# A change to a kernel

A Trainium2 kernel in Tile for eight cores. Each change is traced through the code before it is run; then its result is given, and at the end why.

## The inputs

From the reference program:

~~~python
D_MODEL = 1024
BATCH = 1
SEQ = 256
DEPTH = 1
MEM_LEN = 256
D_RNN = D_MODEL
LRU_HEADS = 16
LRU_HEAD_DIM = D_RNN // LRU_HEADS
LRU_CONV = 4
LRU_C = 8.0
D_CONV = D_MODEL
CONF_KERNEL = 31
N_BRANCH = 2
D_IN = 2 * D_RNN + 2 * D_CONV + N_BRANCH * D_MODEL
XA_HEADS = 4
XA_HEAD_DIM = D_MODEL // XA_HEADS
N_EXPERTS = 32
TOP_K = 4
D_EXPERT = D_MODEL
SWIGLU_ALPHA = 1.702
SWIGLU_LIMIT = 7.0
MOE_BLOCK = 256
NORM_EPS = 1e-5
kernel_name = "hybrid_rglru_conformer_xattn_moe_encoder"
~~~

The reference program's inputs, by name, type and shape, before any split over the cores:

~~~text
x: bfloat16 [1, 256, 1024]
mem: bfloat16 [1, 256, 1024]
norm_mix_g: bfloat16 [1, 1024]
w_in: bfloat16 [1, 1024, 6144]
b_branch_gate: bfloat16 [1, 2, 1024]
lru_conv_w: bfloat16 [1, 4, 1024]
lru_conv_b: bfloat16 [1, 1024]
lru_w_a: bfloat16 [1, 2, 16, 64, 64]
lru_b_a: bfloat16 [1, 2, 1024]
lru_w_i: bfloat16 [1, 2, 16, 64, 64]
lru_b_i: bfloat16 [1, 2, 1024]
lru_lambda: bfloat16 [1, 2, 1024]
w_rnn_out: bfloat16 [1, 1024, 1024]
conf_dw_w: bfloat16 [1, 31, 1024]
conf_dw_b: bfloat16 [1, 1024]
conf_ln_g: bfloat16 [1, 1024]
conf_ln_b: bfloat16 [1, 1024]
w_conf_out: bfloat16 [1, 1024, 1024]
w_out: bfloat16 [1, 1024, 1024]
norm_xa_g: bfloat16 [1, 1024]
norm_mem_g: bfloat16 [1, 1024]
xa_w_q: bfloat16 [1, 1024, 1024]
xa_w_kv: bfloat16 [1, 1024, 2048]
xa_w_o: bfloat16 [1, 1024, 1024]
norm_ffn_g: bfloat16 [1, 1024]
router_w: bfloat16 [1, 1024, 32]
router_b: bfloat16 [1, 32]
exp_w_up: bfloat16 [1, 32, 1024, 2048]
exp_b_up: bfloat16 [1, 32, 2048]
exp_w_down: bfloat16 [1, 32, 1024, 1024]
exp_b_down: bfloat16 [1, 32, 1024]
final_norm_g: bfloat16 [1024]
~~~

## The kernel

This version passes the check below. Parts that the changes do not touch are left out, as marked.

~~~python
import concourse.bass as bass
from concourse import mybir
BF = mybir.dt.bfloat16
F32 = mybir.dt.float32
I32 = mybir.dt.int32
AF = mybir.ActivationFunctionType
ALU = mybir.AluOpType
AX = mybir.AxisListType
ALL = ("core_a", "core_b", "hbm")
RG = [list(range(8))]
EPS = 1e-5
DEBUG = ""
NRING = 6
SLOT = 4096
NTMP = 12
CAP = 64
DEPTH = 4
def input_shard_spec():
    col = (None, None, ALL)
    return {
        "b_branch_gate": col,
        "lru_conv_w": col,
        "lru_conv_b": (None, ALL),
        "lru_w_a": (None, None, ALL, None, None),
        "lru_b_a": col,
# ... lines 26 to 46 left out
def kernel(tc, ins, outs):
    nc = tc.nc
    V, S, G, T = nc.vector, nc.scalar, nc.gpsimd, nc.tensor
    out = outs[0]
    def dep(a, b):
        tc.add_manual_dep(
            a.ins, b.ins.name,
            mybir.DependencyInfo(mybir.DependencyClass.Sync, mybir.DependencyReason.DATA),
            reason="bounded load queue")
    with tc.sbuf_pool(name="cst", bufs=1) as cp, tc.sbuf_pool(name="tmp", bufs=NTMP) as tp, tc.sbuf_pool(name="big", bufs=1) as bp:
        names = [0]
        def sb(shape, dt=F32, pool=cp):
            names[0] += 1
            return pool.tile(shape, dt, name=f"t{names[0]}")
        def tmp(shape, dt=F32):
            return tp.tile(shape, dt, name="tmp")
        def at(off, shape, dt=BF):
            names[0] += 1
            return bp.tile(shape, dt, name=f"b{names[0]}", offset=int(off))
        M1 = [i * SLOT for i in range(9)]
        M2 = [(9 + i) * SLOT for i in range(7)]
        M3 = [(16 + i) * SLOT for i in range(4)]
        RS = [(20 + i) * SLOT for i in range(NRING)]
        st_sb, stg = sb([128, 4]), sb([128, 8, 4])
        yr, yrg = sb([128, 512], BF), at(M3[0], [128, 8, 512])
        sl, slg = [sb([128, 256], BF) for _ in range(2)], [at(M3[2 + a], [128, 8, 256]) for a in range(2)]
        x2p, x2g = [sb([128, 97]) for _ in range(2)], [sb([128, 8, 97]) for _ in range(2)]
        part, rec = sb([128, 2, 1024], BF), sb([128, 8, 2, 128], BF)
        x3p, x3g = sb([128, 130]), sb([128, 8, 130])
        mgo, x1p, oo = ([sb([128, w], d) for _ in range(2)] for w, d in ((256, BF), (129, F32), (256, BF)))
        ident = sb([128, 128], BF)
        G.memset(ident[:], 0.0)
        G.affine_select(out=ident[:], in_=ident[:], compare_op=ALU.not_equal, fill=1.0, base=0,
                        pattern=[[-1, 128]], channel_multiplier=1)
        mhalf = sb([128, 4])
        V.memset(mhalf[:], -0.5)
        pid = nc.sync.partition_id()
        xt = at(M1[3], [128, 2, 1024])
        nc.sync.dma_start(out=xt[:], in_=ins["x"][0].rearrange("(a p) f -> p a f", p=128))
        R1, R2 = sb([64, 128], BF), sb([32, 128], BF)
        V.memset(R1[32:64, :], 0.0)
        V.memset(R2[:], 0.0)
        row = {}
        n = 0
        for nm, ap, cnt, eng in (
            ("dw", ins["conf_dw_w"][0], 31, 1),
            ("gmix", ins["norm_mix_g"][0].rearrange("(k p) -> k p", p=128), 8, 1),
            ("cw", ins["lru_conv_w"][0], 4, 1), ("cb", ins["lru_conv_b"][:, :], 1, 1),
            ("ba", ins["lru_b_a"][0], 2, 0), ("bi", ins["lru_b_i"][0], 2, 0), ("lam", ins["lru_lambda"][0], 2, 0),
            ("db", ins["conf_dw_b"][:, :], 1, 0), ("lg", ins["conf_ln_g"][:, :], 1, 0),
            ("lb", ins["conf_ln_b"][:, :], 1, 0), ("bg", ins["b_branch_gate"][0], 2, 0),
            ("gxa", ins["norm_xa_g"][:, :], 1, 0), ("gff", ins["norm_ffn_g"][:, :], 1, 0),
            ("gmem", ins["norm_mem_g"][0].rearrange("(k p) -> k p", p=128), 8, 0),
        ):
            if nm == "ba":
                n = 64
            row[nm] = (n, cnt, ap)
            if eng:
                S.dma_start(out=R1[n:n + cnt, :], in_=ap)
            n += cnt
        S.activation(sb([128, 1])[:], mhalf[:, 0:1], AF.Tanh)
        def small(*nms):
            for nm in nms:
                n, c, ap = row[nm]
                nc.sync.dma_start(out=R2[n - 64:n - 64 + c, :], in_=ap)
        wbd = at(M1[6] + 8960, [128, 4, 128])
        G.memset(wbd[:], 0.0)
        def gatew(gi, nm):
            for h in range(2):
                nc.sync.dma_start(
                    out=wbd[h * 64:(h + 1) * 64, gi:gi + 2, h * 64:(h + 1) * 64],
                    in_=ins[nm][0, :, h].rearrange("z i j -> i z j"))
        wi = at(M1[0], [128, 6, 8, 128])
        wv_in = ins["w_in"][0].rearrange("(k p) (s f) -> p s k f", p=128, s=6)
        def load_wi(s):
            nc.sync.dma_start(out=wi[:, s], in_=wv_in[:, s, :, bass.ds(pid * 128, 128)])
        load_wi(3)
        load_wi(2)
        gatew(0, "lru_w_a")
        load_wi(0)
        gatew(2, "lru_w_i")
        small("ba", "bi")
        load_wi(1)
        small("lam", "db", "lg")
        load_wi(4)
        small("lb", "bg")
        load_wi(5)
        small("gmem", "gxa", "gff")
        pidv = nc.vector.partition_id()
        memt = at(M2[0], [128, 2, 1024])
        nc.sync.dma_start(out=memt[:], in_=ins["mem"][0].rearrange("(a p) f -> p a f", p=128))
        def colw(nm, off):
            t = at(off, [128, 8, 128])
            nc.sync.dma_start(out=t[:], in_=ins[nm][0].rearrange("(k p) f -> p k f", p=128))
            return t
        rw, rbr, fgr, bup, bdn = sb([128, 32], BF), sb([1, 32], BF), sb([1, 128], BF), sb([64, 128], BF), sb([4, 1024], BF)
# ... lines 143 to 146 left out
        nc.sync.dma_start(out=wk[:], in_=kvv[:, :, bass.ds((pid // 2) * 256, 256)])
        nc.sync.dma_start(out=rbr[:], in_=ins["router_b"][:, :])
        nc.sync.dma_start(out=wv[:], in_=kvv[:, :, bass.ds(pid * 128 + 1024, 128)])
        nc.sync.dma_start(out=fgr[:], in_=ins["final_norm_g"][:].rearrange("(o f) -> o f", o=1))
        wcf = colw("w_conf_out", M2[3] + 2048)
        nc.sync.dma_start(out=bup[:], in_=ins["exp_b_up"][0].rearrange("e (f p) -> (e f) p", p=128))
        wout = colw("w_out", M2[4])
        nc.sync.dma_start(out=bdn[:], in_=ins["exp_b_down"][0])
        nc.sync.dma_start(out=wq[:], in_=ins["xa_w_q"][0].rearrange("(k p) f -> p k f", p=128))
        wo = colw("xa_w_o", M2[4] + 2048)
        prev = []
        order = RS + [M2[0], M2[1], M2[2], M1[5], M1[8]] + M3 + [M2[3], M1[0], M1[1], M2[5], M2[6], M1[2], M1[3], M1[4], M2[4], M1[6], M1[7]]
        cnt = [0]
        def wtile():
            cnt[0] += 1
            return at(order[(cnt[0] - 1) % len(order)], [128, 2, 1024])
        def stream(t, src):
            for h in range(2):
                d = nc.sync.dma_start(out=t[:, h], in_=src[h])
                if len(prev) >= DEPTH:
                    dep(d, prev[-DEPTH])
                prev.append(d)
# ... lines 169 to 180 left out
        def stream_to(n_):
            while done[0] < min(n_, len(srcs)):
                t = wtile()
                kind, e, src = srcs[done[0]]
                stream(t, src)
                bank[kind][e].append(t)
                done[0] += 1
        def used():
            freed[0] += 1
            stream_to(freed[0] + len(order))
# ... lines 191 to 195 left out
        G.affine_select(out=tri[:], in_=tri[:], compare_op=ALU.is_ge, fill=0.0, base=0,
                        pattern=[[1, 128]], channel_multiplier=-1)
# ... lines 198 to 211 left out
        sem = list(cc.sems)
        def split(dst, src):
            S.copy(dst[:, 0], src)
            V.tensor_tensor(dst[:, 1], src, dst[:, 0], op=ALU.subtract)
        def gather(dst, src):
            s = sem.pop()
            nd = len(dst.shape)
            inc = cc.remote_dma_broadcast_einops(dst[:], src[:], remote_sem=s, repeat="R p f -> S p R f")
            cc.wait_inc(s, inc, acquire=[dst[:]])
        def pow_m05(dst, src, n_):
            G.tensor_tensor(dst, src, mhalf[:, 0:n_], op=ALU.pow)
        def rstd_of(ss, n_=2):
            t = sb([128, n_])
            r = sb([128, n_])
            V.tensor_scalar(t[:], ss, 1.0 / 1024, EPS, op0=ALU.mult, op1=ALU.add)
            pow_m05(r[:], t[:], n_)
            return r
# ... lines 229 to 231 left out
        def ps(shape, dt=F32):
            return pp.tile(shape, dt, name="ps")
        def mm(o, l, r, i, n_):
            T.matmul(o, l, r, start=(i == 0), stop=(i == n_ - 1))
        wrm = sb([128, 512], BF)
        V.memset(wrm[:], 0.0)
        pw = ps([128, 512])
        for _ in range(14):
            T.matmul(pw[:], wrm[:, 0:128], wrm[:], start=True, stop=True)
        vec = sb([128, 96])
        pv = ps([128, 64], BF)
        T.transpose(pv[:, 0:64], R1[:], ident[0:64, 0:64])
        V.tensor_copy(vec[:, 0:64], pv[:, 0:64])
        def vc(nm, i=0, w=1):
            return vec[:, row[nm][0] + i:row[nm][0] + i + w]
        hvec = sb([128, 96])
        def hv(nm, i=0, w=1):
            return hvec[:, row[nm][0] + i:row[nm][0] + i + w]
        vecb, hident, dg = sb([128, 64], BF), sb([128, 128], BF), at(M1[6], [128, 35, 128])
        sp, ch, nch = sb([128, 2]), sb([128, 2]), sb([128, 2])
        bro, rwf = sb([128, 160]), sb([128, 32])
        rb, fg = bro[:, 0:32], bro[:, 32:160]
        def prep_vectors():
            V.tensor_scalar(hident[:], ident[:], 0.5, None, op0=ALU.mult)
            V.tensor_copy(vecb[:], vec[:, 0:64])
            for j in range(16):
                S.activation(dg[:, j], hident[:], AF.Copy, scale=vc("dw", j))
            G.tensor_tensor(dg[:, 16:31], hident[:].unsqueeze(1).to_broadcast([128, 15, 128]),
                            vecb[:, 16:31].unsqueeze(2).to_broadcast([128, 15, 128]), op=ALU.mult)
            V.tensor_tensor(dg[:, 31:35], identf[:].unsqueeze(1).to_broadcast([128, 4, 128]),
                            vc("cw", 0, 4).unsqueeze(2).to_broadcast([128, 4, 128]), op=ALU.mult)
        def prep_lambda():
            pv2 = ps([128, 32], BF)
            T.transpose(pv2[:], R2[:], ident[0:32, 0:32])
            V.tensor_copy(vec[:, 64:96], pv2[:])
            V.tensor_scalar(hvec[:], vec[:], 0.5, None, op0=ALU.mult)
            u0, u1, u2, u3 = sb([128, 2]), sb([128, 2]), sb([128, 2]), sb([128, 2])
            V.tensor_scalar(u0[:], vc("lam", 0, 2), -1.0, None, op0=ALU.mult)
            V.tensor_tensor(u0[:], u0[:], vc("lam", 0, 2), op=ALU.max)
            S.activation(u1[:], u0[:], AF.Exp, scale=-1.0)
            V.tensor_scalar(u2[:], u1[:], 1.0, None, op0=ALU.add)
            S.activation(u3[:], u2[:], AF.Ln)
            V.tensor_scalar(u0[:], u2[:], -1.0, None, op0=ALU.add)
            V.tensor_tensor(u0[:], u1[:], u0[:], op=ALU.subtract)
            V.reciprocal(u2[:], u2[:])
            V.tensor_tensor(u0[:], u0[:], u2[:], op=ALU.mult)
            V.tensor_tensor(u3[:], u3[:], u0[:], op=ALU.add)
            V.tensor_scalar(u0[:], vc("lam", 0, 2), -1.0, 0.0, op0=ALU.mult, op1=ALU.max)
            V.tensor_tensor(sp[:], u0[:], u3[:], op=ALU.add)
            V.tensor_scalar(ch[:], sp[:], -4.0, None, op0=ALU.mult)
            V.tensor_scalar(nch[:], sp[:], 4.0, None, op0=ALU.mult)
        def prep_rows():
            pb = ps([128, 160])
            T.matmul(pb[:, 0:32], onesb[0:1, :], rbr[:], start=True, stop=True)
            T.matmul(pb[:, 32:160], onesb[0:1, :], fgr[:], start=True, stop=True)
            V.tensor_copy(bro[:], pb[:])
            V.tensor_copy(rwf[:], rw[:])
        def norm_stats(src):
            ss = sb([128, 2])
            junk, jv = tmp([128, 1024], BF), tmp([128, 1024], BF)
            V.tensor_tensor_reduce(out=jv[:], in0=src[:, 1], in1=src[:, 1], scale=1.0, scalar=0.0, op0=ALU.mult, op1=ALU.add, accum_out=ss[:, 1:2])
            S.activation(junk[:], src[:, 0], AF.Square, accum_out=ss[:, 0:1])
            return ss
        def norm_T(src, q, gname, o):
            p = ps([128, 4, 256], BF)
            for k in range(4):
                for a in range(2):
                    T.transpose(p[:, k, a * 128:(a + 1) * 128], src[:, a, (q * 4 + k) * 128:(q * 4 + k + 1) * 128], ident[:])
            return p
        def norm_split(p, ks, gname, o):
            for k in ks:
                for q in range(2):
                    S.activation(o[:, q * 4 + k, 0], p[q][:, k], AF.Copy, scale=vc(gname, q * 4 + k))
                for q in range(2):
                    kk = q * 4 + k
                    V.scalar_tensor_tensor(o[:, kk, 1], p[q][:, k], vc(gname, kk), o[:, kk, 0], op0=ALU.mult, op1=ALU.subtract)
        def bcast_rows(cols):
            w = cols.shape[1]
            p = ps([128, w * 128])
            for j in range(w):
                T.matmul(p[:, j * 128:(j + 1) * 128], cols[:, j:j + 1].to_broadcast([128, 128]), identf[:], start=True, stop=True)
            return p
        ET = mybir.EngineType
        order_cm = tc.manual_schedule(engines={ET.PE, ET.DVE, ET.Activation})
        order_cm.__enter__()
        ssx = norm_stats(xt)
        hT = at(M1[4], [128, 8, 2, 256])
        ph = [norm_T(xt, q, "gmix", hT) for q in range(2)]
        pwm = ps([128, 512])
        for _ in range(4):
            T.matmul(pwm[:], wrm[:, 0:128], wrm[:], start=True, stop=True)
        norm_split(ph, range(4), "gmix", hT)
        rx = rstd_of(ssx[:])
        rbc = sb([128, 256])
        korder = [(q * 4 + k, h) for k in range(4) for q in range(2) for h in range(2)]
        def zacc(p, s, lo=0, hi=16):
            for i in range(lo, hi):
                k, h = korder[i]
                mm(p[:], wi[:, s, k], hT[:, k, h], i, 16)
        def zout(p):
            o = tmp([128, 256])
            V.tensor_tensor(o[:], p[:], rbc[:], op=ALU.mult)
            return o
        pzg = ps([128, 256])
        zacc(pzg, 3)
        prb = bcast_rows(rx)
        S.copy(rbc[:], prb[:])
        prep_vectors()
        zg = zout(pzg)
        pzv = ps([128, 256])
        zacc(pzv, 2)
        thg = tmp([128, 256])
        S.activation(thg[:], zg[:], AF.Tanh, scale=0.5)
        zv = zout(pzv)
        pzr = ps([128, 256])
        zacc(pzr, 0)
        vf = tmp([128, 256])
        V.scalar_tensor_tensor(vf[:], thg[:], 1.0, zv[:], op0=ALU.add, op1=ALU.mult)
        split(vpad[:, :, 15:271], vf[:])
        zr = zout(pzr)
        split(xpad[:, :, 2:258], zr[:])
        pc, pxc = ps([128, 256]), ps([128, 256])
        xc, xcs = sb([128, 256]), sb([128, 2, 256], BF)
        pr, pi = ps([128, 2, 256]), ps([128, 2, 256])
        def conv(lo, hi):
            for j in range(lo, hi):
                mm(pc[:], dg[:, j // 2], vpad[:, j % 2, j // 2:j // 2 + 256], j, 62)
        conv(0, 16)
        for i in range(8):
            mm(pxc[:], dg[:, 31 + i // 2], xpad[:, i % 2, i // 2:i // 2 + 256], i, 8)
        V.tensor_scalar(xc[:], pxc[:], vc("cb"), None, op0=ALU.add)
        split(xcs, xc[:])
        conv(16, 26)
        for pz, w0 in ((pr, 0), (pi, 2)):
            for z in range(2):
                for q in range(2):
                    mm(pz[:, z], wbd[:, w0 + z], xcs[:, q], q, 2)
        conv(26, 32)
        prep_lambda()
        conv(32, 62)
        ssm = norm_stats(memt)
        thr, thi = tmp([128, 2, 256]), tmp([128, 2, 256])
        av, qv = tmp([128, 2, 256]), tmp([128, 2, 256])
        for z in range(2):
            S.activation(thr[:, z], pr[:, z], AF.Tanh, scale=0.5, bias=hv("ba", z))
        for z in range(2):
            S.activation(av[:, z], thr[:, z], AF.Exp, scale=ch[:, z:z + 1], bias=ch[:, z:z + 1])
        for z in range(2):
            S.activation(qv[:, z], thr[:, z], AF.Tanh, scale=nch[:, z:z + 1], bias=nch[:, z:z + 1])
        for z in range(2):
            S.activation(thi[:, z], pi[:, z], AF.Tanh, scale=0.5, bias=hv("bi", z))
        a2, uu = tmp([128, 2, 256]), tmp([128, 2, 256])
        G.tensor_tensor(a2[:], av[:], av[:], op=ALU.mult)
        for z in range(2):
            V.scalar_tensor_tensor(uu[:, z], thi[:, z], 1.0, xc[:], op0=ALU.add, op1=ALU.mult)
        V.scalar_tensor_tensor(a2[:], a2[:], 1.0, qv[:], op0=ALU.add, op1=ALU.mult)
        c2 = sb([128, 2, 256])
        V.tensor_scalar(c2[:, 0], pc[:], vc("db"), None, op0=ALU.add)
        S.activation(c2[:, 1], c2[:, 0], AF.Square)
        S.activation(a2[:], a2[:], AF.Sqrt)
        pzgr = ps([128, 256])
        zacc(pzgr, 1, 0, 8)
        pst = ps([128, 4])
        for a in range(2):
            for q in range(2):
                T.matmul(pst[:, 2 * q + a:2 * q + a + 1], c2[:, q, a * 128:(a + 1) * 128], onesf[:, 0:1], start=True, stop=True)
        zacc(pzgr, 1, 8, 16)
        V.tensor_copy(st_sb[:], pst[:])
        gather(stg, st_sb)
        V.scalar_tensor_tensor(uu[:], uu[:], 0.5, a2[:], op0=ALU.mult, op1=ALU.mult)
        hf, hb = tmp([128, 256]), tmp([128, 258])
        V.tensor_tensor_scan(hf[:], av[:, 0], uu[:, 0], 0.0, op0=ALU.mult, op1=ALU.add)
        zgr = zout(pzgr)
        V.tensor_tensor_scan(hb[:, 256:0:-1], av[:, 1, ::-1], uu[:, 1, ::-1], 0.0, op0=ALU.mult, op1=ALU.add)
        sg, tg, ge = tmp([128, 256]), tmp([128, 256]), tmp([128, 256])
        S.activation(sg[:], zgr[:], AF.Square)
        G.tensor_tensor(hf[:], hf[:], hb[:, 1:257], op=ALU.add)
        V.tensor_scalar(sg[:], sg[:], 0.044715, 1.0, op0=ALU.mult, op1=ALU.add)
        V.tensor_tensor(sg[:], sg[:], zgr[:], op=ALU.mult)
        S.activation(tg[:], sg[:], AF.Tanh, scale=0.7978845608028654)
        tg0, tg1 = sb([128, 256]), sb([128, 256])
        pz0, pz1 = ps([128, 256]), ps([128, 256])
        zacc(pz0, 4)
        zacc(pz1, 5)
        tot = sb([128, 4])
        V.tensor_reduce(tot[:], stg[:].rearrange("p r s -> p s r"), axis=AX.X, op=ALU.add)
        mv, ab = sb([128, 4]), sb([128, 4])
        V.tensor_scalar(mv[:], tot[:], 1.0 / 1024, None, op0=ALU.mult)
        mq = sb([128, 2])
        V.scalar_tensor_tensor(ge[:], tg[:], 1.0, zgr[:], op0=ALU.add, op1=ALU.mult)
        V.tensor_tensor(mq[:], mv[:, 0:2], mv[:, 0:2], op=ALU.mult)
        V.tensor_tensor(mq[:], mv[:, 2:4], mq[:], op=ALU.subtract)
        V.tensor_scalar(mq[:], mq[:], 0.0, EPS, op0=ALU.max, op1=ALU.add)
        pow_m05(ab[:, 0:2], mq[:], 2)
        V.scalar_tensor_tensor(hf[:], ge[:], 0.5, hf[:], op0=ALU.mult, op1=ALU.mult)
        split(yr[:].rearrange("p (h t) -> p h t", h=2), hf[:])
        V.scalar_tensor_tensor(ab[:, 2:4], mv[:, 0:2], -1.0, ab[:, 0:2], op0=ALU.mult, op1=ALU.mult)
        gather(yrg, yr)
        pab = bcast_rows(ab)
        z0 = zout(pz0)
        S.activation(tg0[:], z0[:], AF.Tanh, scale=0.5, bias=hv("bg", 0))
        H = [slice(a * 128, (a + 1) * 128) for a in range(2)]
        cn, thn = tmp([128, 256]), tmp([128, 256])
        V.tensor_tensor(cn[:], c2[:, 0], pab[:, 0:256], op=ALU.mult)
        V.tensor_tensor(cn[:], cn[:], pab[:, 256:512], op=ALU.add)
        S.activation(thn[:], cn[:], AF.Tanh, scale=hv("lg"), bias=hv("lb"))
        V.tensor_scalar(cn[:], cn[:], hv("lg"), hv("lb"), op0=ALU.mult, op1=ALU.add)
        for a in range(2):
            V.scalar_tensor_tensor(cn[:, H[a]], thn[:, H[a]], 1.0, cn[:, H[a]], op0=ALU.add, op1=ALU.mult)
            split(sl[a][:].rearrange("p (h t) -> p h t", h=2), cn[:, H[a]])
            gather(slg[a], sl[a])
        z1 = zout(pz1)
        S.activation(tg1[:], z1[:], AF.Tanh, scale=0.5, bias=hv("bg", 1))
        mT = at(M2[1], [128, 8, 2, 256])
        pm = [norm_T(memt, q, "gmem", mT) for q in range(2)]
        mr = rstd_of(ssm[:])
        norm_split(pm, (0, 1), "gmem", mT)
        def mm2(o, w, x, a=None):
            for k in range(16):
                c = (k % 2) * 256 if a is None else (k % 2) * 128
                mm(o[:], w[:, k // 2], x[:, k // 2, c:c + (256 if a is None else 128)], k, 16)
        pya = ps([128, 256])
        mm2(pya, wrnn, yrg)
        V.scalar_tensor_tensor(tg0[:], tg0[:], 1.0, pya[:], op0=ALU.add, op1=ALU.mult)
        xo = sb([128, 2, 128], BF)
        V.tensor_copy(xo[:], xt[:, :, bass.ds(pidv * 128, 128)])
        pxo = ps([128, 256], BF)
        for a in range(2):
            T.transpose(pxo[:, H[a]], xo[:, a], ident[:])
        xT = sb([128, 256])
        S.copy(xT[:], pxo[:])
        mbc = bcast_rows(mr)
        cc_cm.__exit__(None, None, None)
        mg, og = ([at(M + a * SLOT, [128, 8, 256]) for a in range(2)] for M in (M1[0], M1[6]))
        x1g = [at(M1[2] + a * 4128, [128, 8, 129], F32) for a in range(2)]
        cc_cm = tc.collective(replica_groups=RG, shared_outs=[t[:] for t in (*mg, *x1g, *og, *x2g, rec, x3g)], sems=10)
        cc = cc_cm.__enter__()
        sem = list(cc.sems)
        stream_to(NRING + 5)
        def merge(a):
            p = ps([128, 128])
            mm2(p, wcf, slg[a], a)
            V.scalar_tensor_tensor(tg1[:, H[a]], tg1[:, H[a]], 1.0, p[:], op0=ALU.add, op1=ALU.mult)
            V.tensor_tensor(tg0[:, H[a]], tg0[:, H[a]], tg1[:, H[a]], op=ALU.add)
            split(mgo[a][:].rearrange("p (h t) -> p h t", h=2), tg0[:, H[a]])
            gather(mg[a], mgo[a])
# ... lines 478 to 482 left out
        def keys(dt):
            p = ps([128, 256])
            for k in range(16):
                mm(p[:], wk[:, k // 2, dt * 128:(dt + 1) * 128], mT[:, k // 2, k % 2], k, 16)
            V.tensor_tensor(KT[:, dt], p[:], mbs[:], op=ALU.mult)
        def values():
            for mt in range(2):
                p = ps([128, 128])
                for k in range(16):
                    mm(p[:], mT[:, k // 2, k % 2, mt * 128:(mt + 1) * 128], wv[:, k // 2], k, 16)
                S.mul(Vm[:, mt], p[:], mr[:, mt:mt + 1])
# ... lines 494 to 529 left out
        for a in range(2):
# ... lines 531 to 541 left out
            PT = sb([128, 2, 128])
# ... lines 543 to 570 left out
        nm, es, ei, rs2 = sb([128, 2]), sb([128, 2]), sb([128, 2]), [None] * 2
        gate, mo, gatef = sb([128, 2, 4], BF), sb([128, 2, 4], BF), sb([128, 2, 4])
        for a in range(2):
# ... lines 574 to 580 left out
            V.tensor_copy(mo[:, a], msk[:, a, bass.ds(pidv * 4, 4)])
            V.tensor_scalar(nm[:, a:a + 1], m8[:, a, 0:1], -1.0, None, op0=ALU.mult)
            S.activation(ex[:, a], lgt[:, a], AF.Exp, bias=nm[:, a:a + 1])
        ppos = ps([128, 3, 4])
        T.matmul(ppos[:, 0], tri[:], mo[:, 0], start=True, stop=True)
        T.matmul(ppos[:, 1], onesb[:], mo[:, 0], start=True, stop=False)
        T.matmul(ppos[:, 1], tri[:], mo[:, 1], start=False, stop=True)
        T.matmul(ppos[:, 2], onesb[:], mo[:, 0], start=True, stop=False)
        T.matmul(ppos[:, 2], onesb[:], mo[:, 1], start=False, stop=True)
        posm = sb([128, 2, 4])
        V.tensor_tensor(posm[:], ppos[:, 0:2], mo[:], op=ALU.mult)
        Sel, SelW = sb([128, 2, 4, CAP], BF), sb([128, 2, 4, CAP], BF)
        for a in range(2):
            for e in range(4):
                V.tensor_scalar(Sel[:, a, e], iot[:], posm[:, a, e:e + 1], rs2[a][:], op0=ALU.is_equal, op1=ALU.mult)
        hg = sb([128, 8, 4 * CAP], BF)
        for k2 in range(4):
            p = ps([128, 2, 4 * CAP])
            for k in range(2):
                for a in range(2):
                    mm(p[:, k], x2g[a][:, k2 * 2 + k, 0:64].bitcast(BF), Sel[:, a].rearrange("p e c -> p (e c)"), a, 2)
            if k2 == 0:
                V.tensor_tensor(ex[:], ex[:], msk[:], op=ALU.mult)
# ... lines 604 to 609 left out
        for a in range(2):
            for e in range(4):
                V.tensor_scalar(SelW[:, a, e], iot[:], posm[:, a, e:e + 1], gatef[:, a, e:e + 1], op0=ALU.is_equal, op1=ALU.mult)
        pgt = ps([4, 256], BF)
        psw = ps([128, 2, 256], BF)
        for a in range(2):
            T.transpose(pgt[:, H[a]], gate[:, a], ident[:])
            for q in range(2):
                T.transpose(psw[:, q, H[a]], SelW[:, a, 2 * q:2 * q + 2].rearrange("p e c -> p (e c)"), ident[:])
        gT, SWT = sb([4, 256], BF), sb([128, 2, 256], BF)
        V.tensor_copy(gT[:], pgt[:])
        S.copy(SWT[:], psw[:])
        psA_cm.__exit__(None, None, None)
        psB_cm = tc.psum_pool(name="psB", bufs=1, reuse_waits="tile")
        pb2 = psB_cm.__enter__()
        acc = pb2.tile([128, 2, 1024], F32, name="acc")
        for a in range(2):
            for h in range(2):
                T.matmul(acc[:, a, h * 512:(h + 1) * 512], gT[:, a * 128:(a + 1) * 128], bdn[:, h * 512:(h + 1) * 512], start=True, stop=False)
        acts = [None] * 4
        def up(e):
            pg = pb2.tile([128, 8, CAP], F32, name="pg")
            pu = pb2.tile([128, 8, CAP], F32, name="pu")
            def reg(f):
                return (pg if f < 8 else pu)[:, f % 8]
            for f in range(16):
                T.matmul(reg(f), bup[:], ident[0:64, e * 16 + f:e * 16 + f + 1].to_broadcast([64, CAP]), start=(f % 8 == 0), stop=False)
            for k in range(8):
                w = wts[k][:].rearrange("p a b -> p (a b)")
                for f in range(16):
                    T.matmul(reg(f), w[:, f * 128:(f + 1) * 128], hg[:, k, e * CAP:(e + 1) * CAP], start=False, stop=(k == 7 and f % 8 == 7))
                used()
            g1, th, u1, t1_ = (tmp([128, 8, CAP]) for _ in range(4))
            act = acts[e] = tmp([128, 8, CAP], BF)
            V.tensor_scalar(g1[:], pg[:], 7.0, None, op0=ALU.min)
            S.activation(th[:], g1[:], AF.Tanh, scale=0.851)
            V.tensor_scalar(u1[:], pu[:], 7.0, -7.0, op0=ALU.min, op1=ALU.max)
            V.scalar_tensor_tensor(t1_[:], th[:], 1.0, g1[:], op0=ALU.add, op1=ALU.mult)
            V.scalar_tensor_tensor(act[:], u1[:], 1.0, t1_[:], op0=ALU.add, op1=ALU.mult)
        ysb = [sb([128, 8, 2, CAP], BF) for _ in range(2)]
        def down(e):
            py = pb2.tile([128, 8, CAP], F32, name="py")
            for f in range(8):
                w = wts[f // 2][:, f % 2]
                for c in range(8):
                    T.matmul(py[:, c], w[:, c * 128:(c + 1) * 128], acts[e][:, f], start=(f == 0 and c == 0), stop=(f == 7 and c == 7))
                if f % 2:
                    used()
            yp = ysb[e // 2]
            S.mul(yp[:, 0:4, e % 2], py[:, 0:4], 0.5)
            V.tensor_scalar(yp[:, 4:8, e % 2], py[:, 4:8], 0.5, None, op0=ALU.mult)
        def combine(q):
            pt = pb2.tile([128, 8, 128], BF, name="pt")
            for c in range(8):
                T.transpose(pt[:, c], ysb[q][:, c].rearrange("p e s -> p (e s)"), ident[:])
            y = sb([128, 1024], BF)
            S.copy(y[:, 0:512], pt[:, 0:4].rearrange("p c s -> p (c s)"))
            V.tensor_copy(y[:, 512:1024], pt[:, 4:8].rearrange("p c s -> p (c s)"))
            for h in range(2):
                for a in range(2):
                    T.matmul(acc[:, a, h * 512:(h + 1) * 512], SWT[:, q, H[a]], y[:, h * 512:(h + 1) * 512], start=False, stop=(q == 1))
        for kind, e in sched:
            wts = bank[kind][e]
            (up if kind == "u" else down)(e)
            if (kind, e) == ("d", 1):
                combine(0)
# ... lines 676 to 680 left out
        inc = cc.remote_dma_broadcast_einops(rec[:], part[:], remote_sem=s, rearrange="R p a (S c) -> S p R a c")
        cc.wait_inc(s, inc, acquire=[rec[:]])
        pf = pb2.tile([128, 2, 128], F32, name="pg")
        for r in range(8):
# ... lines 685 to 712 left out
~~~

## The check

Each version is built for the chip and then run in the instruction-level simulator with its race detector on. The run must end, and the outputs must be finite and agree with the reference within bounds. A version can fail by a data race, a semaphore race, a deadlock, NaN or inf, wrong values, a read of memory that it has not written, or a refusal by the build. The simulator fills memory that was never written with NaN and refuses most reads of bytes that still belong to an earlier tile. Tile gives a tile its slot at its first write; tiles of one tag take their slots in the order in which the code first writes them, while other ready work may be reordered; a deadlock over slots is found when the kernel is built.

## Change 1, to the kernel above

~~~diff
--- before.py
+++ after.py
@@ -10,7 +10,7 @@
 RG = [list(range(8))]
 EPS = 1e-5
 DEBUG = ""
-NRING = 6
+NRING = 4
 SLOT = 4096
 NTMP = 12
 CAP = 64
@@ -63,15 +63,16 @@
         def at(off, shape, dt=BF):
             names[0] += 1
             return bp.tile(shape, dt, name=f"b{names[0]}", offset=int(off))
-        M1 = [i * SLOT for i in range(9)]
-        M2 = [(9 + i) * SLOT for i in range(7)]
-        M3 = [(16 + i) * SLOT for i in range(4)]
-        RS = [(20 + i) * SLOT for i in range(NRING)]
+        BX = 0
+        M1 = [24832 + i * SLOT for i in range(9)]
+        M2 = [24832 + (9 + i) * SLOT for i in range(7)]
+        M3 = [24832 + (16 + i) * SLOT for i in range(4)]
+        RS = [24832 + (20 + i) * SLOT for i in range(NRING)]
         st_sb, stg = sb([128, 4]), sb([128, 8, 4])
         yr, yrg = sb([128, 512], BF), at(M3[0], [128, 8, 512])
         sl, slg = [sb([128, 256], BF) for _ in range(2)], [at(M3[2 + a], [128, 8, 256]) for a in range(2)]
         x2p, x2g = [sb([128, 97]) for _ in range(2)], [sb([128, 8, 97]) for _ in range(2)]
-        part, rec = sb([128, 2, 1024], BF), sb([128, 8, 2, 128], BF)
+        rec = sb([128, 8, 2, 128], BF)
         x3p, x3g = sb([128, 130]), sb([128, 8, 130])
         mgo, x1p, oo = ([sb([128, w], d) for _ in range(2)] for w, d in ((256, BF), (129, F32), (256, BF)))
         ident = sb([128, 128], BF)
@@ -83,32 +84,31 @@
         pid = nc.sync.partition_id()
         xt = at(M1[3], [128, 2, 1024])
         nc.sync.dma_start(out=xt[:], in_=ins["x"][0].rearrange("(a p) f -> p a f", p=128))
-        R1, R2 = sb([64, 128], BF), sb([32, 128], BF)
-        V.memset(R1[32:64, :], 0.0)
-        V.memset(R2[:], 0.0)
+        R0, R1, R2 = sb([8, 128], BF), sb([44, 128], BF), sb([16, 128], BF)
         row = {}
         n = 0
         for nm, ap, cnt, eng in (
-            ("dw", ins["conf_dw_w"][0], 31, 1),
-            ("gmix", ins["norm_mix_g"][0].rearrange("(k p) -> k p", p=128), 8, 1),
-            ("cw", ins["lru_conv_w"][0], 4, 1), ("cb", ins["lru_conv_b"][:, :], 1, 1),
-            ("ba", ins["lru_b_a"][0], 2, 0), ("bi", ins["lru_b_i"][0], 2, 0), ("lam", ins["lru_lambda"][0], 2, 0),
+            ("gmix", ins["norm_mix_g"][0].rearrange("(k p) -> k p", p=128), 8, R0),
+            ("dw", ins["conf_dw_w"][0], 31, R1),
+            ("cw", ins["lru_conv_w"][0], 4, R1), ("cb", ins["lru_conv_b"][:, :], 1, R1),
+            ("lam", ins["lru_lambda"][0], 2, R1), ("ba", ins["lru_b_a"][0], 2, R1), ("bi", ins["lru_b_i"][0], 2, R1),
             ("db", ins["conf_dw_b"][:, :], 1, 0), ("lg", ins["conf_ln_g"][:, :], 1, 0),
             ("lb", ins["conf_ln_b"][:, :], 1, 0), ("bg", ins["b_branch_gate"][0], 2, 0),
             ("gxa", ins["norm_xa_g"][:, :], 1, 0), ("gff", ins["norm_ffn_g"][:, :], 1, 0),
             ("gmem", ins["norm_mem_g"][0].rearrange("(k p) -> k p", p=128), 8, 0),
         ):
-            if nm == "ba":
-                n = 64
+            n = {"dw": 8, "db": 52}.get(nm, n)
             row[nm] = (n, cnt, ap)
             if eng:
-                S.dma_start(out=R1[n:n + cnt, :], in_=ap)
+                n0 = n - (0 if eng is R0 else 8)
+                S.dma_start(out=eng[n0:n0 + cnt, :], in_=ap)
+            if nm == "cb":
+                S.activation(sb([128, 1])[:], mhalf[:, 0:1], AF.Tanh)
             n += cnt
-        S.activation(sb([128, 1])[:], mhalf[:, 0:1], AF.Tanh)
         def small(*nms):
             for nm in nms:
                 n, c, ap = row[nm]
-                nc.sync.dma_start(out=R2[n - 64:n - 64 + c, :], in_=ap)
+                nc.sync.dma_start(out=R2[n - 52:n - 52 + c, :], in_=ap)
         wbd = at(M1[6] + 8960, [128, 4, 128])
         G.memset(wbd[:], 0.0)
         def gatew(gi, nm):
@@ -125,9 +125,8 @@
         gatew(0, "lru_w_a")
         load_wi(0)
         gatew(2, "lru_w_i")
-        small("ba", "bi")
         load_wi(1)
-        small("lam", "db", "lg")
+        small("db", "lg")
         load_wi(4)
         small("lb", "bg")
         load_wi(5)
@@ -155,7 +154,7 @@
         nc.sync.dma_start(out=wq[:], in_=ins["xa_w_q"][0].rearrange("(k p) f -> p k f", p=128))
         wo = colw("xa_w_o", M2[4] + 2048)
         prev = []
-        order = RS + [M2[0], M2[1], M2[2], M1[5], M1[8]] + M3 + [M2[3], M1[0], M1[1], M2[5], M2[6], M1[2], M1[3], M1[4], M2[4], M1[6], M1[7]]
+        order = RS + [M1[6], M1[7], M1[8]] + M1[0:6] + [M2[0]] + M3 + [M2[3], M2[1], M2[2], M2[5], M2[6], M2[4]]
         cnt = [0]
         def wtile():
             cnt[0] += 1
@@ -236,12 +235,11 @@
         wrm = sb([128, 512], BF)
         V.memset(wrm[:], 0.0)
         pw = ps([128, 512])
-        for _ in range(14):
-            T.matmul(pw[:], wrm[:, 0:128], wrm[:], start=True, stop=True)
         vec = sb([128, 96])
-        pv = ps([128, 64], BF)
-        T.transpose(pv[:, 0:64], R1[:], ident[0:64, 0:64])
-        V.tensor_copy(vec[:, 0:64], pv[:, 0:64])
+        def rows(R, n, lo):
+            p = ps([128, n], BF)
+            T.transpose(p[:], R[:], ident[0:n, 0:n])
+            V.tensor_copy(vec[:, lo:lo + n], p[:])
         def vc(nm, i=0, w=1):
             return vec[:, row[nm][0] + i:row[nm][0] + i + w]
         hvec = sb([128, 96])
@@ -254,23 +252,25 @@
         def prep_vectors():
             V.tensor_scalar(hident[:], ident[:], 0.5, None, op0=ALU.mult)
             V.tensor_copy(vecb[:], vec[:, 0:64])
-            for j in range(16):
-                S.activation(dg[:, j], hident[:], AF.Copy, scale=vc("dw", j))
+            V.tensor_scalar(hvec[:, 0:52], vec[:, 0:52], 0.5, None, op0=ALU.mult)
+            d0 = row["dw"][0] + 16
             G.tensor_tensor(dg[:, 16:31], hident[:].unsqueeze(1).to_broadcast([128, 15, 128]),
-                            vecb[:, 16:31].unsqueeze(2).to_broadcast([128, 15, 128]), op=ALU.mult)
+                            vecb[:, d0:d0 + 15].unsqueeze(2).to_broadcast([128, 15, 128]), op=ALU.mult)
+        def taps(js):
+            for j in js:
+                V.tensor_scalar(dg[:, j], hident[:], vc("dw", j), None, op0=ALU.mult)
+        def taps4():
             V.tensor_tensor(dg[:, 31:35], identf[:].unsqueeze(1).to_broadcast([128, 4, 128]),
                             vc("cw", 0, 4).unsqueeze(2).to_broadcast([128, 4, 128]), op=ALU.mult)
         def prep_lambda():
-            pv2 = ps([128, 32], BF)
-            T.transpose(pv2[:], R2[:], ident[0:32, 0:32])
-            V.tensor_copy(vec[:, 64:96], pv2[:])
-            V.tensor_scalar(hvec[:], vec[:], 0.5, None, op0=ALU.mult)
             u0, u1, u2, u3 = sb([128, 2]), sb([128, 2]), sb([128, 2]), sb([128, 2])
             V.tensor_scalar(u0[:], vc("lam", 0, 2), -1.0, None, op0=ALU.mult)
             V.tensor_tensor(u0[:], u0[:], vc("lam", 0, 2), op=ALU.max)
             S.activation(u1[:], u0[:], AF.Exp, scale=-1.0)
+            yield
             V.tensor_scalar(u2[:], u1[:], 1.0, None, op0=ALU.add)
             S.activation(u3[:], u2[:], AF.Ln)
+            yield
             V.tensor_scalar(u0[:], u2[:], -1.0, None, op0=ALU.add)
             V.tensor_tensor(u0[:], u1[:], u0[:], op=ALU.subtract)
             V.reciprocal(u2[:], u2[:])
@@ -280,6 +280,7 @@
             V.tensor_tensor(sp[:], u0[:], u3[:], op=ALU.add)
             V.tensor_scalar(ch[:], sp[:], -4.0, None, op0=ALU.mult)
             V.tensor_scalar(nch[:], sp[:], 4.0, None, op0=ALU.mult)
+            yield
         def prep_rows():
             pb = ps([128, 160])
             T.matmul(pb[:, 0:32], onesb[0:1, :], rbr[:], start=True, stop=True)
@@ -292,19 +293,19 @@
             V.tensor_tensor_reduce(out=jv[:], in0=src[:, 1], in1=src[:, 1], scale=1.0, scalar=0.0, op0=ALU.mult, op1=ALU.add, accum_out=ss[:, 1:2])
             S.activation(junk[:], src[:, 0], AF.Square, accum_out=ss[:, 0:1])
             return ss
-        def norm_T(src, q, gname, o):
-            p = ps([128, 4, 256], BF)
-            for k in range(4):
+        def norm_T(src):
+            pq = [ps([128, 2, 256], BF) for _ in range(4)]
+            for k in range(8):
                 for a in range(2):
-                    T.transpose(p[:, k, a * 128:(a + 1) * 128], src[:, a, (q * 4 + k) * 128:(q * 4 + k + 1) * 128], ident[:])
-            return p
-        def norm_split(p, ks, gname, o):
-            for k in ks:
-                for q in range(2):
-                    S.activation(o[:, q * 4 + k, 0], p[q][:, k], AF.Copy, scale=vc(gname, q * 4 + k))
-                for q in range(2):
-                    kk = q * 4 + k
-                    V.scalar_tensor_tensor(o[:, kk, 1], p[q][:, k], vc(gname, kk), o[:, kk, 0], op0=ALU.mult, op1=ALU.subtract)
+                    T.transpose(pq[k // 2][:, k % 2, a * 128:(a + 1) * 128], src[:, a, k * 128:(k + 1) * 128], ident[:])
+            return pq
+        def norm_split(pq, ks, gname, o):
+            for b in ks:
+                for i in range(2):
+                    S.activation(o[:, 2 * b + i, 0], pq[b][:, i], AF.Copy, scale=vc(gname, 2 * b + i))
+                for i in range(2):
+                    kk = 2 * b + i
+                    V.scalar_tensor_tensor(o[:, kk, 1], pq[b][:, i], vc(gname, kk), o[:, kk, 0], op0=ALU.mult, op1=ALU.subtract)
         def bcast_rows(cols):
             w = cols.shape[1]
             p = ps([128, w * 128])
@@ -316,18 +317,24 @@
         order_cm.__enter__()
         ssx = norm_stats(xt)
         hT = at(M1[4], [128, 8, 2, 256])
-        ph = [norm_T(xt, q, "gmix", hT) for q in range(2)]
-        pwm = ps([128, 512])
-        for _ in range(4):
-            T.matmul(pwm[:], wrm[:, 0:128], wrm[:], start=True, stop=True)
+        def warm(n):
+            p = ps([128, 512])
+            for _ in range(n):
+                T.matmul(p[:], wrm[:, 0:128], wrm[:], start=True, stop=True)
+        warm(4)
+        ph = norm_T(xt)
+        rows(R0, 8, 0)
+        warm(4)
+        rows(R1, 44, 8)
+        rx = rstd_of(ssx[:])
+        prep_vectors()
         norm_split(ph, range(4), "gmix", hT)
-        rx = rstd_of(ssx[:])
+        lam_steps = prep_lambda()
+        next(lam_steps)
         rbc = sb([128, 256])
-        korder = [(q * 4 + k, h) for k in range(4) for q in range(2) for h in range(2)]
         def zacc(p, s, lo=0, hi=16):
             for i in range(lo, hi):
-                k, h = korder[i]
-                mm(p[:], wi[:, s, k], hT[:, k, h], i, 16)
+                mm(p[:], wi[:, s, i // 2], hT[:, i // 2, i % 2], i, 16)
         def zout(p):
             o = tmp([128, 256])
             V.tensor_tensor(o[:], p[:], rbc[:], op=ALU.mult)
@@ -335,19 +342,24 @@
         pzg = ps([128, 256])
         zacc(pzg, 3)
         prb = bcast_rows(rx)
+        next(lam_steps)
         S.copy(rbc[:], prb[:])
-        prep_vectors()
+        taps(range(0, 6))
         zg = zout(pzg)
         pzv = ps([128, 256])
         zacc(pzv, 2)
         thg = tmp([128, 256])
         S.activation(thg[:], zg[:], AF.Tanh, scale=0.5)
+        taps(range(6, 14))
         zv = zout(pzv)
+        vf = tmp([128, 256])
+        V.scalar_tensor_tensor(vf[:], thg[:], 1.0, zv[:], op0=ALU.add, op1=ALU.mult)
         pzr = ps([128, 256])
         zacc(pzr, 0)
-        vf = tmp([128, 256])
-        V.scalar_tensor_tensor(vf[:], thg[:], 1.0, zv[:], op0=ALU.add, op1=ALU.mult)
         split(vpad[:, :, 15:271], vf[:])
+        taps(range(14, 16))
+        taps4()
+        next(lam_steps)
         zr = zout(pzr)
         split(xpad[:, :, 2:258], zr[:])
         pc, pxc = ps([128, 256]), ps([128, 256])
@@ -366,10 +378,7 @@
             for z in range(2):
                 for q in range(2):
                     mm(pz[:, z], wbd[:, w0 + z], xcs[:, q], q, 2)
-        conv(26, 32)
-        prep_lambda()
-        conv(32, 62)
-        ssm = norm_stats(memt)
+        conv(26, 62)
         thr, thi = tmp([128, 2, 256]), tmp([128, 2, 256])
         av, qv = tmp([128, 2, 256]), tmp([128, 2, 256])
         for z in range(2):
@@ -385,10 +394,17 @@
         for z in range(2):
             V.scalar_tensor_tensor(uu[:, z], thi[:, z], 1.0, xc[:], op0=ALU.add, op1=ALU.mult)
         V.scalar_tensor_tensor(a2[:], a2[:], 1.0, qv[:], op0=ALU.add, op1=ALU.mult)
+        S.activation(a2[:], a2[:], AF.Sqrt)
+        V.scalar_tensor_tensor(uu[:], uu[:], 0.5, a2[:], op0=ALU.mult, op1=ALU.mult)
+        hf, hb = tmp([128, 256]), tmp([128, 258])
+        V.tensor_tensor_scan(hf[:], av[:, 0], uu[:, 0], 0.0, op0=ALU.mult, op1=ALU.add)
+        rows(R2, 16, 52)
         c2 = sb([128, 2, 256])
         V.tensor_scalar(c2[:, 0], pc[:], vc("db"), None, op0=ALU.add)
         S.activation(c2[:, 1], c2[:, 0], AF.Square)
-        S.activation(a2[:], a2[:], AF.Sqrt)
+        V.tensor_tensor_scan(hb[:, 256:0:-1], av[:, 1, ::-1], uu[:, 1, ::-1], 0.0, op0=ALU.mult, op1=ALU.add)
+        G.tensor_tensor(hf[:], hf[:], hb[:, 1:257], op=ALU.add)
+        V.tensor_scalar(hvec[:, 52:68], vec[:, 52:68], 0.5, None, op0=ALU.mult)
         pzgr = ps([128, 256])
         zacc(pzgr, 1, 0, 8)
         pst = ps([128, 4])
@@ -398,14 +414,9 @@
         zacc(pzgr, 1, 8, 16)
         V.tensor_copy(st_sb[:], pst[:])
         gather(stg, st_sb)
-        V.scalar_tensor_tensor(uu[:], uu[:], 0.5, a2[:], op0=ALU.mult, op1=ALU.mult)
-        hf, hb = tmp([128, 256]), tmp([128, 258])
-        V.tensor_tensor_scan(hf[:], av[:, 0], uu[:, 0], 0.0, op0=ALU.mult, op1=ALU.add)
         zgr = zout(pzgr)
-        V.tensor_tensor_scan(hb[:, 256:0:-1], av[:, 1, ::-1], uu[:, 1, ::-1], 0.0, op0=ALU.mult, op1=ALU.add)
         sg, tg, ge = tmp([128, 256]), tmp([128, 256]), tmp([128, 256])
         S.activation(sg[:], zgr[:], AF.Square)
-        G.tensor_tensor(hf[:], hf[:], hb[:, 1:257], op=ALU.add)
         V.tensor_scalar(sg[:], sg[:], 0.044715, 1.0, op0=ALU.mult, op1=ALU.add)
         V.tensor_tensor(sg[:], sg[:], zgr[:], op=ALU.mult)
         S.activation(tg[:], sg[:], AF.Tanh, scale=0.7978845608028654)
@@ -414,18 +425,18 @@
         zacc(pz0, 4)
         zacc(pz1, 5)
         tot = sb([128, 4])
+        mv, ab, mq = sb([128, 4]), sb([128, 4]), sb([128, 2])
+        ssm = norm_stats(memt)
+        V.scalar_tensor_tensor(ge[:], tg[:], 1.0, zgr[:], op0=ALU.add, op1=ALU.mult)
         V.tensor_reduce(tot[:], stg[:].rearrange("p r s -> p s r"), axis=AX.X, op=ALU.add)
-        mv, ab = sb([128, 4]), sb([128, 4])
         V.tensor_scalar(mv[:], tot[:], 1.0 / 1024, None, op0=ALU.mult)
-        mq = sb([128, 2])
-        V.scalar_tensor_tensor(ge[:], tg[:], 1.0, zgr[:], op0=ALU.add, op1=ALU.mult)
         V.tensor_tensor(mq[:], mv[:, 0:2], mv[:, 0:2], op=ALU.mult)
         V.tensor_tensor(mq[:], mv[:, 2:4], mq[:], op=ALU.subtract)
         V.tensor_scalar(mq[:], mq[:], 0.0, EPS, op0=ALU.max, op1=ALU.add)
         pow_m05(ab[:, 0:2], mq[:], 2)
         V.scalar_tensor_tensor(hf[:], ge[:], 0.5, hf[:], op0=ALU.mult, op1=ALU.mult)
+        V.scalar_tensor_tensor(ab[:, 2:4], mv[:, 0:2], -1.0, ab[:, 0:2], op0=ALU.mult, op1=ALU.mult)
         split(yr[:].rearrange("p (h t) -> p h t", h=2), hf[:])
-        V.scalar_tensor_tensor(ab[:, 2:4], mv[:, 0:2], -1.0, ab[:, 0:2], op0=ALU.mult, op1=ALU.mult)
         gather(yrg, yr)
         pab = bcast_rows(ab)
         z0 = zout(pz0)
@@ -443,7 +454,7 @@
         z1 = zout(pz1)
         S.activation(tg1[:], z1[:], AF.Tanh, scale=0.5, bias=hv("bg", 1))
         mT = at(M2[1], [128, 8, 2, 256])
-        pm = [norm_T(memt, q, "gmem", mT) for q in range(2)]
+        pm = norm_T(memt)
         mr = rstd_of(ssm[:])
         norm_split(pm, (0, 1), "gmem", mT)
         def mm2(o, w, x, a=None):
@@ -462,8 +473,8 @@
         S.copy(xT[:], pxo[:])
         mbc = bcast_rows(mr)
         cc_cm.__exit__(None, None, None)
-        mg, og = ([at(M + a * SLOT, [128, 8, 256]) for a in range(2)] for M in (M1[0], M1[6]))
-        x1g = [at(M1[2] + a * 4128, [128, 8, 129], F32) for a in range(2)]
+        mg, og = ([at(M + a * SLOT, [128, 8, 256]) for a in range(2)] for M in (BX, BX + 8192))
+        x1g = [at(BX + 16384 + a * 4128, [128, 8, 129], F32) for a in range(2)]
         cc_cm = tc.collective(replica_groups=RG, shared_outs=[t[:] for t in (*mg, *x1g, *og, *x2g, rec, x3g)], sems=10)
         cc = cc_cm.__enter__()
         sem = list(cc.sems)
@@ -589,11 +600,11 @@
         T.matmul(ppos[:, 2], onesb[:], mo[:, 1], start=False, stop=True)
         posm = sb([128, 2, 4])
         V.tensor_tensor(posm[:], ppos[:, 0:2], mo[:], op=ALU.mult)
-        Sel, SelW = sb([128, 2, 4, CAP], BF), sb([128, 2, 4, CAP], BF)
+        Sel, SelW = at(BX + 16384, [128, 2, 4, CAP]), at(BX + 17408, [128, 2, 4, CAP])
         for a in range(2):
             for e in range(4):
                 V.tensor_scalar(Sel[:, a, e], iot[:], posm[:, a, e:e + 1], rs2[a][:], op0=ALU.is_equal, op1=ALU.mult)
-        hg = sb([128, 8, 4 * CAP], BF)
+        hg = at(BX, [128, 8, 4 * CAP])
         for k2 in range(4):
             p = ps([128, 2, 4 * CAP])
             for k in range(2):
@@ -616,7 +627,7 @@
             T.transpose(pgt[:, H[a]], gate[:, a], ident[:])
             for q in range(2):
                 T.transpose(psw[:, q, H[a]], SelW[:, a, 2 * q:2 * q + 2].rearrange("p e c -> p (e c)"), ident[:])
-        gT, SWT = sb([4, 256], BF), sb([128, 2, 256], BF)
+        gT, SWT = sb([4, 256], BF), at(BX + 18432, [128, 2, 256])
         V.tensor_copy(gT[:], pgt[:])
         S.copy(SWT[:], psw[:])
         psA_cm.__exit__(None, None, None)
@@ -646,7 +657,8 @@
             V.tensor_scalar(u1[:], pu[:], 7.0, -7.0, op0=ALU.min, op1=ALU.max)
             V.scalar_tensor_tensor(t1_[:], th[:], 1.0, g1[:], op0=ALU.add, op1=ALU.mult)
             V.scalar_tensor_tensor(act[:], u1[:], 1.0, t1_[:], op0=ALU.add, op1=ALU.mult)
-        ysb = [sb([128, 8, 2, CAP], BF) for _ in range(2)]
+        ysb = [at(BX + 4096 + q * 2048, [128, 8, 2, CAP]) for q in range(2)]
+        part = at(BX + 12288, [128, 2, 1024])
         def down(e):
             py = pb2.tile([128, 8, CAP], F32, name="py")
             for f in range(8):
@@ -662,7 +674,7 @@
             pt = pb2.tile([128, 8, 128], BF, name="pt")
             for c in range(8):
                 T.transpose(pt[:, c], ysb[q][:, c].rearrange("p e s -> p (e s)"), ident[:])
-            y = sb([128, 1024], BF)
+            y = at(BX + 8192 + q * 2048, [128, 1024])
             S.copy(y[:, 0:512], pt[:, 0:4].rearrange("p c s -> p (c s)"))
             V.tensor_copy(y[:, 512:1024], pt[:, 4:8].rearrange("p c s -> p (c s)"))
             for h in range(2):
~~~

### Trace

1. The diff in order.
- `NRING` goes from 6 to 4. `M1`, `M2`, `M3`, `RS` shift by 24832 and `BX = 0` opens a new low region of `big`. `part` leaves `cst`.
- `R1`/`R2` become `R0 [8,128]`, `R1 [44,128]`, `R2 [16,128]`. Both `V.memset` lines go, the row table is renumbered, and `ba`, `bi`, `lam` move to the ScalarE queue.
- `order` is permuted. The 14 warm-up matmuls go. `rows()` replaces the two transposes into `vec`.
- `prep_vectors` is split into `taps` and `taps4`, with `hvec` written in parts. `prep_lambda` becomes a generator.
- `norm_T`/`norm_split` use four PSUM tiles of tag `ps`. `korder` goes.
- The scans, `Sqrt`, `ssm` and `ab` move. `rows(R2,16,52)` lands before `c2`.
- `mg`, `og`, `x1g`, `Sel`, `SelW`, `hg`, `SWT`, `ysb`, `part`, `y` go to `BX` offsets.

2. Space. `big` ended at 26·4096 = 106496 and now ends at 24832 + 24·4096 = 123136, which is 16640 more. `cst` loses `part` 4096, `Sel` and `SelW` 2048, `hg` 4096, `SWT` 1024, `ysb` 4096 and `y` 4096, a total of 19456; it gains `R0`, 256. The net is 2560 bytes less, so this cannot create an overflow.

3. `BX` overlaps. `mg` takes 0–8192, `og` 8192–16384, `x1g` 16384–24640, below 24832. Later `hg` takes 0–4096 (`mg[0]`), `ysb` 4096–8192 (`mg[1]`), `y` 8192–12288 (`og[0]`), `part` 12288–16384 (`og[1]`), `Sel` 16384, `SelW` 17408, and `SWT` 18432–19456 (`x1g[0]`). The new tiles among themselves are disjoint. Could a peer still be writing `mg`? The printed `gather` ends in `cc.wait_inc(s, inc, acquire=[dst[:]])`, so consumers follow full arrival, and later tiles at those offsets wait for the earlier tile's release. The attention lines that read `og` and `x1g` are left out in part; the printed lines show no clash.

4. Weight stream. `order` has 4+3+6+1+4+1+5 = 24 slots; all `M1`, `M2`, `M3` indices appear once. Tile 25 reuses slot 0 and is requested by `stream_to(freed[0] + len(order))` with `freed[0] = 1`, after tile 1 was used. `stream_to(NRING + 5)` asks for 9: four ring slots, `M1[6]`, `M1[7]`, `M1[8]`, `M1[0]`, `M1[1]`. Those held `dg`, `wbd` and `wi`, whose printed readers precede the call. No cycle appears there.

5. PSUM tag `ps`. The early order of first writes is `warm` 1, `ph` 4, `rows(R0)` 1, `warm` 1, `rows(R1)` 1, `pzg`. The pool's `bufs` is on left-out lines. The `warm` tiles have no reader and are free after their matmuls, `ph` is drained by `norm_split` on ScalarE and VectorE, and `rows` tiles by a `tensor_copy`. None of these drains needs a later PE write. `pw` is never written now, so it takes no slot. Later `pz0`, `pz1`, `pab`, `pm` ×4 make seven, and `pm[2]`, `pm[3]` wait for a split that is left out. No deadlock follows from printed lines.

6. Row numbers. `gmix` 0–8. `dw` starts at 8 and ends at 39. `cw` 39–43, `cb` 43–44, `lam` 44–46, `ba` 46–48, `bi` 48–50. Then `{"dw": 8, "db": 52}` jumps to 52: `db` 52, `lg` 53, `lb` 54, `bg` 55–57, `gxa` 57, `gff` 58, `gmem` 59–67. The gap 50, 51 has no name.

7. Who writes `R1`? The DMAs write `eng[n0:n0 + cnt, :]` with `n0 = n - 8`. First trip: `dw` fills 0–31. Middle: `cb` fills 35. Last: `bi` fills 40–42. Rows 42 and 43 of the 44 receive nothing. The deleted `V.memset(R1[32:64, :], 0.0)` used to cover such a tail, and no added line replaces it.

8. Who reads them? `rows(R1, 44, 8)` runs `T.transpose(p[:], R[:], ident[0:n, 0:n])` with `R[:]` being all 44 partitions, so rows 42 and 43 are operands on every schedule. The Trainium skill describes a PE transpose as a MATMUL with the data as one operand and identity as the other. If the simulator multiplies, NaN·0 spreads NaN into all 44 columns of `vec`; if it only moves data, NaN stays in columns 50 and 51. Either way bytes that no instruction wrote have been read.

9. `R2` shows the same shape: `small` fills 52–67, that is rows 0–15 exclusive of 15, and `rows(R2, 16, 52)` reads 16 rows with the `R2` memset removed. Row 15 is unwritten.

10. `vec` itself. `prep_vectors` runs `V.tensor_copy(vecb[:], vec[:, 0:64])` after only `rows(R0, 8, 0)` and `rows(R1, 44, 8)`, hence 0–52. Columns 52–64 are written by `rows(R2, 16, 52)` much later. This copy also reads unwritten bytes. Its consumer takes only `vecb[:, 24:39]`, so those twelve columns would not reach a result by themselves. Likewise `hvec[:, 0:52]` reads columns 50 and 51, which no name uses.

11. Remaining moves. `lam_steps` is advanced three times, each ending at a `yield`; `ch` and `nch` are set in the third, before their `Exp` and `Tanh`. `hv("ba")` and `hv("bi")` lie in columns 46–50, written by the `hvec[:, 0:52]` line. `hv("bg")`, `hv("lg")`, `hv("lb")` lie in 52–57, written after `rows(R2)`. `dg` 0–16 come from `taps`, 16–31 from GpSimd with `d0 = 24`, 31–35 from `taps4`, all before `conv`. `a2`, `uu`, `hf`, `hb` keep their dependency order. These close.

12. The transpose widths 8, 44 and 16 are even and step 1, so the two-slot pairing of 2-byte PE transposes that the Trainium skill warns about puts every element at its own address.

13. Weighing. The `BX` reuse, stream order and PSUM order close as far as printed. The unwritten rows 42 and 43 of `R1`, read by the transpose, are certain and come first; the `vecb` copy and row 15 of `R2` follow. The likeliest report is a read of never-written memory, with NaN on the way as the next candidate. A pass remains possible only if such reads are tolerated and the transpose moves NaN without spreading it.

Verdict before the run: it reads memory that it has not written, or goes out of bounds (chance of passing: 17 in 100).

### Result

The version produced NaN or inf.

~~~text
concourse.bass_interp.WorkerFailure: Worker process crashed during simulation: 1 (exit code 1), 2 (exit code 1), 3 (exit code 1), 4 (exit code 1), 5 (exit code 1), 6 (exit code 1), 7 (exit code 1), 8 (exit code 1)
Worker 1 raised bass_rust.NonfiniteError: ps_284 has 256 nan elements, 4.545454545454546%
(The other workers' errors are in this exception's `raised`, and on stderr.)
~~~

## Trying a fix

Steps 7 and 8 found it: `ps_284` with 256 NaN in 4.545% has 5632 elements, `[128, 44]`; two columns by 128 partitions are rows 42 and 43 of `R1`. The repair transposes 42 rows, and also closes steps 9 and 10: row 15 of `R2`, unwritten `vec` columns.

~~~diff
--- before.py
+++ after.py
@@ -85,5 +85,6 @@
         xt = at(M1[3], [128, 2, 1024])
         nc.sync.dma_start(out=xt[:], in_=ins["x"][0].rearrange("(a p) f -> p a f", p=128))
-        R0, R1, R2 = sb([8, 128], BF), sb([44, 128], BF), sb([16, 128], BF)
+        R0, R1, R2 = sb([8, 128], BF), sb([42, 128], BF), sb([16, 128], BF)
+        V.memset(R2[:], 0.0)
         row = {}
         n = 0
@@ -252,6 +253,6 @@
         def prep_vectors():
             V.tensor_scalar(hident[:], ident[:], 0.5, None, op0=ALU.mult)
-            V.tensor_copy(vecb[:], vec[:, 0:64])
-            V.tensor_scalar(hvec[:, 0:52], vec[:, 0:52], 0.5, None, op0=ALU.mult)
+            V.tensor_copy(vecb[:, 0:50], vec[:, 0:50])
+            V.tensor_scalar(hvec[:, 0:50], vec[:, 0:50], 0.5, None, op0=ALU.mult)
             d0 = row["dw"][0] + 16
             G.tensor_tensor(dg[:, 16:31], hident[:].unsqueeze(1).to_broadcast([128, 15, 128]),
@@ -326,5 +327,5 @@
         rows(R0, 8, 0)
         warm(4)
-        rows(R1, 44, 8)
+        rows(R1, 42, 8)
         rx = rstd_of(ssx[:])
         prep_vectors()
~~~

The loads fill all 42 rows of `R1`, and the width stays even. The early copies stop at column 50, past `bi` at 48–50. The `R2` memset covers row 15, and its loads wait for it. Columns 50 and 51 have no reader in the printed lines. No space is added. The remaining risk is a second fault behind this early one, in the `BX` reuse, the stream order or the left-out attention lines. Chance of passing: 77 in 100.

The patched version passed the check.

The run confirms that rows 42 and 43 were the fault that stopped the check; no second fault shows, and the patched version was not run on a chip. The patch cures it: the unwritten rows and columns are no longer read. It gives up one part of the change, since `V.memset(R2[:], 0.0)` is back and the `R2` loads wait for it. No run tested the `R2`, `vecb` or `hvec` hunks alone.

## Why change 1 failed

The deciding rule is the check's: memory that was never written holds NaN. In the passing kernel `V.memset(R1[32:64, :], 0.0)` and `V.memset(R2[:], 0.0)` covered the rows that no load fills.

If a chip's transpose also only moves data, the two columns would hold leftover bytes there that no result uses, and only the checker objects.

The trace in hindsight. The verdict named a read of unwritten memory, where the run reported NaN. Steps 7 and 8 decided it. Step 13's "The likeliest report is a read of never-written memory" is false: the simulator let the read pass and flagged the PSUM tile.

Step 5's "None of these drains needs a later PE write" is also false: `norm_split` drains `ph` with `scale=vc(gname, ...)` for `"gmix"`, which comes from the later transpose of `rows(R0, 8, 0)`. The patched version keeps that order and passes.

Step 8's open doubt is settled for the simulator: two columns, not 44. Steps 9 and 10 named further unwritten reads, which no run tested alone; the patched version has none of them. Steps 3, 4 and 5 rested partly on left-out lines.

To carry over. When a change deletes a memset and resizes a staging tile filled by row DMAs, count the rows actually written against the rows the transpose reads, and do the same for every wide copy of its result.
